# A change to a kernel

A Trainium2 kernel in raw Bass. Each change is traced through the code before it is run; then its result is given, and at the end why.

## The inputs

From the reference program:

~~~python
D_MODEL = 1024
BATCH = 1
SEQ = 256
DEPTH = 2
GRID_W = 64
CTX_LEN = 256
FNET_GROUPS = 4
FNET_GROUP_DIM = 128
FNET_WIDTH = FNET_GROUPS * FNET_GROUP_DIM
NA_HEADS = 8
NA_HEAD_DIM = 64
NA_WIDTH = NA_HEADS * NA_HEAD_DIM
NA_KH = 8
NA_KW = 16
NA_SCALE = NA_HEAD_DIM ** -0.5
MLA_HEADS = 8
MLA_Q_LORA = 256
MLA_KV_LORA = 128
MLA_NOPE_DIM = 64
MLA_ROPE_DIM = 32
MLA_V_DIM = 64
MLA_WIDTH = MLA_HEADS * MLA_V_DIM
MLA_SCALE = (MLA_NOPE_DIM + MLA_ROPE_DIM) ** -0.5
ATTN_BLOCK = 128
ROPE_BASE = 10000.0
N_BRANCH = 3
BRANCH_DIM = 512
FFN_HIDDEN = -(-8 * D_MODEL // (3 * 256)) * 256
NORM_EPS = 1e-5
DEEPNORM_ALPHA = (2 * DEPTH) ** 0.25
DEEPNORM_BETA = (8 * DEPTH) ** -0.25
IN_SIZES = (FNET_WIDTH, NA_WIDTH, NA_WIDTH, NA_WIDTH, MLA_Q_LORA, MLA_KV_LORA, MLA_ROPE_DIM, N_BRANCH * D_MODEL)
IN_DIM = int(sum(IN_SIZES))
IN_OFFSETS = [int(v) for v in np.cumsum(IN_SIZES)[:-1]]
N_MIXERS = 2
N_LAYERS_A = (DEPTH + N_MIXERS - 1) // N_MIXERS
LRU_WIDTH = D_MODEL
def setup_inputs(seed=0):
    out = dict(first_inputs(seed))
    for name, value in second_inputs(seed + 1).items():
        if name != "x":
            out[name + "_2"] = value
    return out
def setup_inputs(seed=0):
    import zlib
    import numpy as np
    out = dict(_drawn_inputs(seed))
    spreads = {}
    factors = {'c_ctx': 3.597,
     'b_mod': 3.173,
     'mla_q_norm_g': 8.0,
     'mla_kv_norm_g': 8.0,
     'w_qr': 4.685,
     'na_rpb': 8.0,
     'norm_mix_g_2': 3.459,
     'lru_b_y_2': 8.0,
     'lru_b_in_2': 6.433,
     'lru_conv_b_2': 5.9,
     'lru_b_a_2': 8.0,
     'lru_b_x_2': 8.0,
     'lru_b_out_2': 22.759,
     'norm_ffn_g_2': 3.703,
     'pool_scale_2': 4.201}
    for name, (base, spread) in spreads.items():
        noise = np.random.default_rng([zlib.crc32(name.encode()), seed]).standard_normal(out[name].shape)
        drawn = base * np.exp(spread * noise) if base else spread * noise
        out[name] = jnp.asarray(drawn.astype(out[name].dtype))
    for name, factor in factors.items():
        out[name] = (out[name] * factor).astype(out[name].dtype)
    return out
~~~

## The kernel

This version passes the check below. Parts that the changes do not touch are left out, as marked.

~~~python
from contextlib import ExitStack
import numpy as np
import concourse.bass as bass
from concourse import mybir
F32 = mybir.dt.float32
F32R = mybir.dt.float32r
ALU = mybir.AluOpType
ACT = mybir.ActivationFunctionType
AX = mybir.AxisListType
P = 128
D = 1024
KT = D // P
SEQ = 256
CTX = 256
TOK = SEQ + CTX
# ... lines 16 to 20 left out
LN_EPS = 1e-5
# ... lines 22 to 28 left out
SHIFT = 48
# ... lines 30 to 45 left out
def constants():
# ... lines 47 to 51 left out
    for half in range(2):
# ... lines 53 to 70 left out
    for half in range(2):
        rows = slice(half * P, half * P + P)
        at = C_DFT + 256 + half * SEQ
        t[:, at:at + SEQ] = np.cos(fn)[rows] * norm
        t[:, at + 512:at + 512 + SEQ] = -np.sin(fn)[rows] * norm
    for g, win in enumerate((2, 4, 8, 16)):
        behind = n[None, :] - n[:, None]
        mix = np.where((behind >= 0) & (behind < win), 1.0 / np.minimum(n + 1, win)[None, :], 0.0) - np.eye(SEQ)
        for half in range(2):
# ... lines 80 to 82 left out
class Quiet:
# ... lines 84 to 88 left out
class Counts:
    def __init__(self, eng, sems, own, dry=False):
        self.eng, self.sems, self.names, self.dry = eng, sems, own, dry
        self.start = {n: 0 for n in sems}
        self.count = {n: 0 for n in own}
        self.turn, self.stride = None, {}
        self.bank = {}
# ... lines 96 to 103 left out
    def at(self, name, further=0):
        return self.value(name, self.start[name] + further)
    def own(self, name):
        return self.value(name, self.count[name])
    def up(self, name, by=1):
        assert name in self.names, name
        self.count[name] += by
        return self.sems[name]
OWN = {
    "sp": ["pair0_loaded", "pair1_loaded", "tokens_loaded", "vectors_loaded", "chunk0_loaded", "chunk1_loaded",
           "chunk2_loaded", "chunk3_loaded", "side_loaded", "out_done"],
# ... lines 115 to 124 stand in the diff
    "pool": ["pool_done", "gated_done", "square_added"],
}
def build(nc, A, out, const):
    stack = ExitStack()
    offset = [16512]
    def sb(name, shape, dt=F32, at=None):
        size = 4
        for s in shape[1:]:
# ... lines 133 to 142 left out
        def at(shift):
            return [both[:, j * n + shift:(j + 1) * n + shift].rearrange("p (k t) -> p k t", k=rows) for j in range(2)]
# ... lines 145 to 164 left out
    def reg(name, at, shape, dt=F32):
        return sb(name, shape, dt, at=REG + 4 * at)
# ... lines 167 to 203 left out
    GB = reg("GB", 0, [P, KT, SEQ])
    XR = reg("XR", 2048, [P, KT, 260])
    XC = reg("XC", 4128, [P, KT, SEQ])
    LA = reg("LA", 6176, [P, KT, SEQ])
    LT = reg("LT", 8224, [P, KT, SEQ])
    GI = reg("GI", 10272, [P, KT, SEQ])
# ... lines 210 to 214 left out
    sem = {n: stack.enter_context(nc.semaphore(n)) for names in OWN.values() for n in names}
    Y8H, Y8L = (YB[:, j * 4 * TOK + SHIFT:(j + 1) * 4 * TOK + SHIFT].rearrange("p (k n) -> p k n", k=KT) for j in range(2))
# ... lines 217 to 246 left out
    class Side:
        flip_at = 3
        def __init__(self, mat, chunk, per_turn=0):
            self.mat, self.chunk, self.per_turn = mat, chunk, per_turn
        def at(self, K):
            return self.chunk if not self.per_turn or K.turn is None else K.turn * self.per_turn + self.chunk
        def sp(self, e, K, j):
# ... lines 254 to 286 left out
        def dve(self, e, K, j):
            e.wait_ge(sem["side_turned"], K.at("side_turned", j + 1))
            c = self.at(K)
            name, first = bmod[self.mat]
            t, r = place[name]
            dyn = K.turn is not None and self.per_turn
            dst = MODT[:, self.mat, bass.ds(4 * c, 4), :] if dyn else MODT[:, self.mat, 4 * c:4 * c + 4, :]
            bias = VEC[:, t, bass.ds(4 * c + (r + first), 4)] if dyn else VEC[:, t, r + first + 4 * c:r + first + 4 * c + 4]
            ps = PS[5][:, 0:12].rearrange("p (q v) -> p q v", v=3)
            e.tensor_tensor(dst, ps, bias.unsqueeze(2).to_broadcast([P, 4, 3]), ALU.add) \
                .then_inc(K.up("side_added"), 1)
    class SideOnDve(Side):
        flip_at = 2
        def __init__(self, mat, chunk, per_turn=0, parts=((0, range(0, 3)), (1, range(3, KT)))):
            super().__init__(mat, chunk, per_turn)
            self.v = 0 if mat < 2 else 2
            self.parts = dict(parts)
        def pe_rows(self, e, K, j):
            pass
        def sums(self, e, K, m):
            for k in self.parts.get(m, ()):
# ... lines 308 to 310 left out
                    e.tensor_scalar(MODROW[:, :], SIDE[:, k, :], v, None, ALU.mult).then_inc(K.up("dve_done"), 1)
                    continue
                e.wait_ge(sem["dve_done"], K.own("dve_done"))
                last = k == KT - 1
                e.scalar_tensor_tensor(out=MODROW[:, :], in0=SIDE[:, k, :], scalar=v, in1=MODROW[:, :], op0=ALU.mult,
                                       op1=ALU.add).then_inc(K.up("side_summed" if last else "dve_done"), 1)
# ... lines 317 to 319 left out
            e.wait_ge(sem["dve_done"], K.own("dve_done"))
# ... lines 321 to 332 left out
        def dve(self, e, K, j):
            e.wait_ge(sem["side_turned"], K.at("side_turned", j + 1))
            c = self.at(K)
            name, first = bmod[self.mat]
            t, r = place[name]
            dyn = K.turn is not None and self.per_turn
            dst = MODT[:, self.mat, bass.ds(4 * c, 4), self.v] if dyn else MODT[:, self.mat, 4 * c:4 * c + 4, self.v]
            bias = VEC[:, t, bass.ds(4 * c + (r + first), 4)] if dyn else VEC[:, t, r + first + 4 * c:r + first + 4 * c + 4]
            e.tensor_tensor(dst, PS[5][:, 0:4], bias, ALU.add).then_inc(K.up("side_added"), 1)
    class Unit:
# ... lines 343 to 350 left out
        nxt = None
# ... lines 352 to 354 left out
        def __init__(self, w=None, cols=None, tokens=None, offs=None, rhs=None, rhs_count=KT, side=None, ready=None,
# ... lines 356 to 372 left out
        def sp(self, e, K):
# ... lines 374 to 382 left out
        def split_act(self, e, K, m, loads):
# ... lines 384 to 386 left out
            e.activation(SH[:, m, 0:kt, :], RAW[p][:, 0:kt, o:o + P], ACT.Copy).then_inc(K.up("weight_high"), 1)
        def split_dve(self, e, K, m):
            p = m // 2
            e.wait_ge(sem["weight_high"], K.at("weight_high", m + 1))
            kt, o = self.kt, self.offs[m]
            e.tensor_tensor(SL[:, m, 0:kt, :], RAW[p][:, 0:kt, o:o + P], SH[:, m, 0:kt, :].bitcast(F32),
                            ALU.subtract).then_inc(K.up("weight_low"), 1)
# ... lines 394 to 403 left out
        def pe(self, e, K):
            waited = -1
            for m, k in self.order():
# ... lines 407 to 427 left out
                if k == self.kt - 1:
                    ins.then_inc(K.up("products"), 1)
# ... lines 430 to 445 left out
        def act(self, e, K):
            for m in range(4):
                if self.mid and m == 2:
                    self.mid.act(e, K)
                e.wait_ge(sem["products"], K.at("products", self.freed(m)))
                self.read_act(e, K, m)
                if self.nxt:
                    self.nxt.split_act(e, K, m, 1 if self.loaded else 2)
        def dve(self, e, K):
            if self.side:
                self.side.sums(e, K, -1)
            for m in range(4):
# ... lines 458 to 463 left out
                e.wait_ge(sem["products"], K.at("products", m + 1))
# ... lines 465 to 467 left out
                if self.nxt:
                    self.nxt.split_dve(e, K, m)
                if self.side:
                    self.side.sums(e, K, m)
        def pool(self, e, K):
            pass
# ... lines 474 to 477 left out
    class Columns(Unit):
# ... lines 479 to 483 left out
    class Copied(Columns):
        read = "aaaa"
        def read_act(self, e, K, m):
            c0, c1 = self.wide(m)
            e.activation(self.dst(m), PS[m][:, 0:c1 - c0], self.func, scale=self.scale).then_inc(K.up("act_read"), 1)
    class Features(Copied):
        def read_act(self, e, K, m):
            e.wait_ge(sem["bias_done"], K.at("bias_done"))
            super().read_act(e, K, m)
    class Compressed(Copied):
        def wide(self, m):
            return self.tokens if m < 2 else (0, TOK)
    class Gelu(Copied):
        def read_act(self, e, K, m):
# ... lines 498 to 503 stand in the diff
                e.wait_ge(sem["products"], K.at("products", m + 1))
                self.nxt.split_act(e, K, m, 2)
        def act(self, e, K):
            for k in range(KT):
                e.activation(LA[:, k, :], LA[:, k, :], ACT.Exp, scale=DER[:, 6, k:k + 1]) \
                    .then_inc(K.up("decay_done"), 1)
            self.split_next(e, K, (0, 1))
            for k in range(KT):
                e.wait_ge(sem["one_minus_a2"], K.at("one_minus_a2", 4 * (k // 4) + 4))
                e.activation(LT[:, k, :], LT[:, k, :], ACT.Sqrt).then_inc(K.up("root_done"), 1)
            self.split_next(e, K, (2, 3))
            for m in range(4):
                self.read_act(e, K, m)
        def pool(self, e, K):
# ... lines 518 to 532 stand in the diff
                e.wait_ge(sem["decay_done"], K.at("decay_done", 4 * half + 4))
                e.tensor_tensor(XR[:, t, 0:SEQ], LA[:, t, :], LA[:, t, :], ALU.mult).then_inc(K.up("dve_done"), 1)
                e.wait_ge(sem["dve_done"], K.own("dve_done"))
                e.scalar_tensor_tensor(out=LT[:, t, :], in0=XR[:, t, 0:SEQ], scalar=1.0, in1=LT[:, t, :], op0=ALU.add,
# ... lines 537 to 546 stand in the diff
        def pe(self, e, K):
            for t in range(4):
                if t == 2 and self.side:
                    self.side.pe_rows(e, K, 0)
                reader, count = K.bank[t]
                e.wait_ge(sem[reader], K.value(reader, count))
                halves = [(0, 2), (2, 4)] if t == 0 else [(0, 4)]
                for m0, m1 in halves:
                    if t == 0:
# ... lines 556 to 562 left out
                ins.then_inc(K.up("products"), 1)
                K.bank[t] = ("act_read", K.s("act_read") + t + 1)
            if self.side:
                self.side.pe_turn(e, K, 0)
        def act(self, e, K):
            for m in range(4):
                e.wait_ge(sem["products"], K.at("products", m + 1))
                self.read_act(e, K, m)
            for m in range(4):
                self.nxt.split_act(e, K, m, 2)
        def read_act(self, e, K, m):
            e.activation(NV[:, m, :], PS[m][:, :], ACT.Copy).then_inc(K.up("act_read"), 1)
    class Branch(Columns):
        kt = 4
        read = "dddd"
        def read_dve(self, e, K, m):
# ... lines 579 to 581 left out
            e.wait_ge(sem["act_read"], K.at("act_read", -4 + m + 1))
# ... lines 583 to 588 left out
            e.tensor_tensor(acc, acc, tmp, ALU.add).then_inc(K.up("dve_done"), 1)
            e.wait_ge(sem["dve_done"], K.own("dve_done"))
            if self.b == 2:
                high, low = H_IN[self.layer]
                e.tensor_copy(high[:, i, c0:c1], acc).then_inc(K.up("dve_done"), 1)
                e.wait_ge(sem["dve_done"], K.own("dve_done"))
                e.tensor_tensor(low[:, i, c0:c1], acc, high[:, i, c0:c1].bitcast(F32), ALU.subtract) \
                    .then_inc(K.up("hidden_low"), 1)
    def stats_pool(e, K, first, tokens, mean):
        c0, c1 = tokens
        def total(t):
# ... lines 600 to 604 left out
            e.tensor_tensor(S1[:, c0:c1], so_far, X[:, t, c0:c1], ALU.add).then_inc(K.up("pool_done"), 1)
        def add_square(t):
            e.wait_ge(sem["tile_squared"], K.at("tile_squared", t + 1 if first else t - 2))
            if t > 1:
                e.wait_ge(sem["square_added"], K.own("square_added"))
            e.tensor_tensor(S2[:, c0:c1], S2[:, c0:c1], SQR[:, t % 2, c0:c1], ALU.add).then_inc(K.up("square_added"), 1)
# ... lines 611 to 616 left out
    class Residual(Columns):
# ... lines 618 to 628 left out
        def dve(self, e, K):
            if self.first and self.stats and K.turn is not None:
                e.wait_ge(sem["pool_done"], K.at("pool_done"))
                e.wait_ge(sem["tile_squared"], K.at("tile_squared"))
            if self.prep:
                self.prep(e, K)
            super().dve(e, K)
        def pool(self, e, K):
            if self.stats:
                stats_pool(e, K, self.first, self.tokens, self.mean)
        def read_act(self, e, K, m):
# ... lines 640 to 649 left out
            e.activation(to, X[:, t, c0:c1], ACT.Square).then_inc(K.up("tile_squared"), 1)
    class UpGated(Columns):
# ... lines 652 to 657 left out
        def read_act(self, e, K, m):
            if m < 2:
                c0, c1 = self.tokens
                e.wait_ge(sem["dve_read"], K.at("dve_read", m - 1))
                e.activation(SG[:, m, c0:c1], PS[m][:, 0:c1 - c0], ACT.Silu).then_inc(K.up("act_read"), 1)
        def read_dve(self, e, K, m):
# ... lines 664 to 668 left out
            e.wait_ge(sem["act_read"], K.at("act_read", j + 1))
# ... lines 670 to 672 left out
            e.tensor_copy(high[:, h, c0:c1], HT[:, j, c0:c1]).then_inc(K.up("dve_done"), 1)
            e.wait_ge(sem["dve_done"], K.own("dve_done"))
            e.tensor_tensor(low[:, h, c0:c1], HT[:, j, c0:c1], high[:, h, c0:c1].bitcast(F32), ALU.subtract) \
                .then_inc(K.up("hidden_low"), 1)
            e.wait_ge(sem["hidden_low"], K.own("hidden_low"))
    class UpSquared(Columns):
        read = "dddd"
        tokens = (0, SEQ)
        def read_act(self, e, K, m):
            e.activation(SG4[:, m, :], PS[m][:, 0:SEQ], ACT.Relu).then_inc(K.up("act_read"), 1)
        def read_dve(self, e, K, m):
            h = self.h0 + m
            e.wait_ge(sem["act_read"], K.at("act_read", m + 1))
# ... lines 686 to 690 left out
            e.tensor_copy(high[:, h, 0:SEQ], ht).then_inc(K.up("dve_done"), 1)
            e.wait_ge(sem["dve_done"], K.own("dve_done"))
            e.tensor_tensor(low[:, h, 0:SEQ], ht, high[:, h, 0:SEQ].bitcast(F32), ALU.subtract).then_inc(K.up("hidden_low"), 1)
# ... lines 694 to 703 left out
    class Norm:
        def __init__(self, tokens=(0, TOK), mean=True, write_x=True, to="a", eps=LN_EPS, stats=False, prep=None,
                     g=None, b=None, sc=None, sh=None, split=False,
                     summed=False, paired=False, home=1):
            self.tokens, self.mean, self.write_x, self.to, self.eps = tokens, mean, write_x, to, eps
            self.stats = stats
            self.summed, self.paired, self.home = summed, paired, home
            self.prep, self.g, self.b, self.sc, self.sh = prep, g, b, sc, sh
            self.split = split
        def sp(self, e, K):
# ... lines 714 to 733 left out
                e.wait_ge(sem["dve_done"], K.at("dve_done"))
# ... lines 735 to 743 left out
                e.wait_ge(sem["tile_squared"], K.at("tile_squared"))
# ... lines 745 to 748 left out
                    e.wait_ge(sem["tile_squared"], K.at("tile_squared"))
# ... lines 750 to 766 left out
                e.tensor_scalar(MU[:, c0:c1], PS[6][:, 0:n], 1.0 / D, None, ALU.mult).then_inc(K.up("dve_done"), 1)
                e.wait_ge(sem["dve_done"], K.own("dve_done"))
                e.tensor_tensor(var, MU[:, c0:c1], MU[:, c0:c1], ALU.mult).then_inc(K.up("dve_done"), 1)
                e.wait_ge(sem["dve_done"], K.own("dve_done"))
                e.scalar_tensor_tensor(out=var, in0=PS[7][:, 0:n], scalar=1.0 / D, in1=var, op0=ALU.mult,
                                       op1=ALU.subtract).then_inc(K.up("dve_done"), 1)
                e.wait_ge(sem["dve_done"], K.own("dve_done"))
# ... lines 774 to 781 left out
            e.wait_ge(sem["root_done"], K.at("root_done", 1))
# ... lines 783 to 789 left out
            e.wait_ge(sem["dve_done"], K.own("dve_done"))
# ... lines 791 to 799 left out
                    e.tensor_copy(high[:, k, c0:c1], a).then_inc(K.up("dve_done"), 1)
                    e.wait_ge(sem["dve_done"], K.own("dve_done"))
# ... lines 802 to 811 left out
                    e.tensor_tensor(t, X[:, k, c0:c1], MU[:, c0:c1], ALU.subtract).then_inc(K.up("dve_done"), 1)
                    e.wait_ge(sem["dve_done"], K.own("dve_done"))
# ... lines 814 to 847 left out
                        e.wait_ge(sem["dve_done"], K.at("dve_done"))
# ... lines 849 to 854 left out
        def pool(self, e, K):
            pass
    class Load:
        def sp(self, e, K):
# ... lines 859 to 861 left out
        def act(self, e, K):
            e.wait_ge(sem["x_turned"], K.at("x_turned"))
            if K.s("hidden_low"):
                e.wait_ge(sem["hidden_low"], K.at("hidden_low"))
            e.dma_start(DFT[:, 0:1280], const[:, C_DFT:C_DFT + 1280]).then_inc(K.up("constants_loaded", 16), 16)
    class LoadRpb(Load):
        def __init__(self, layer):
            self.layer = layer
        def act(self, e, K):
            e.wait_ge(sem["input_low"], K.at("input_low"))
            flat = A["na_rpb"].rearrange("l h a b -> (l h a b)")
            for r in range(2):
                first = flat.offset + self.layer * 3720 + 464 - (10 - r) * 31 - 15 - 63
                src = bass.AP(flat.tensor, first, [[1, GRID_W], [465, HEADS], [1, RPB_RUN]])
                e.dma_start(RPB[64 * r:64 * r + 64, :, :], src).then_inc(K.up("rpb_loaded", 16), 16)
    class LoadLatentWeights(Load):
        def __init__(self, layer):
            self.layer = layer
        def act(self, e, K):
            e.wait_ge(sem["side_rows"], K.at("side_rows"))
            w_uq, w_qr = (A[n][self.layer].rearrange("(k p) (h c) -> p k h c", p=P, h=HEADS) for n in ("w_uq", "w_qr"))
            for k in range(2):
                e.dma_start(W96[:, k, :, 0:64], w_uq[:, k]).then_inc(K.up("latent_w_loaded", 16), 16)
                e.dma_start(W96[:, k, :, 64:96], w_qr[:, k]).then_inc(K.up("latent_w_loaded", 16), 16)
            e.dma_start(WUK, A["w_uk"][self.layer]).then_inc(K.up("latent_w_loaded", 16), 16)
            e.dma_start(WUV, A["w_uv"][self.layer]).then_inc(K.up("latent_w_loaded", 16), 16)
    class LoadWindows(Load):
        def act(self, e, K):
            e.wait_ge(sem["hidden_low"], K.at("hidden_low"))
            src = const[:, C_POOL:C_ALL].rearrange("p (g t n) -> p g t n", g=4, t=2)
            e.dma_start(MIX[:, :, :, :], src).then_inc(K.up("constants_loaded", 16), 16)
    class Fourier:
        def __init__(self, streams):
            self.streams = streams
            self.high, self.low = Y_IN[2 - streams]
        def sp(self, e, K):
# ... lines 898 to 900 left out
            e.wait_ge(sem["act_read"], K.at("act_read", -4))
# ... lines 902 to 946 left out
        def dve(self, e, K):
            for s in range(self.streams):
                for gp in range(2):
                    e.wait_ge(sem["branch_high"], K.at("branch_high", 2 * s + gp + 1))
                    y = slice(2 * gp, 2 * gp + 2), slice(s * SEQ, (s + 1) * SEQ)
                    e.tensor_tensor(self.low[:, y[0], y[1]], PS[4 + gp][:, :].rearrange("p (g n) -> p g n", g=2),
                                    self.high[:, y[0], y[1]].bitcast(F32), ALU.subtract).then_inc(K.up("branch_low"), 1)
    class Bias:
        def sp(self, e, K):
            pass
        pe = act = pool = sp
        def dve(self, e, K):
            e.wait_ge(sem["rpb_loaded"], K.at("rpb_loaded"))
            e.wait_ge(sem["act_read"], K.at("act_read"))
            for h in range(HEADS):
                base = RPB[:, h, 0:RPB_RUN]
                skew = bass.AP(base.tensor, base.offset + RPB_RUN - 1, [list(base.ap[0]), [-31, 6], [-1, GRID_W]])
                win = CON[:, C_WIN:C_WIN + GRID_W].unsqueeze(1).to_broadcast([P, 6, GRID_W])
                e.tensor_tensor(BIAS[:, h, :, :], skew, win, ALU.min).then_inc(K.up("bias_done"), 1)
    class Attention:
# ... lines 967 to 969 left out
        def __init__(self, kind, streams):
            self.kind = kind
            self.high, self.low = Y_IN[2 - streams]
            self.steps = [(s, 2 * hp + j, qt) for s in range(streams) for hp in range(HEADS // 2) for qt in range(2)
                          for j in range(2)]
            self.pairs = len(self.steps) // 4
        def sp(self, e, K):
# ... lines 977 to 990 left out
        def pe(self, e, K):
            V = NV if self.kind == "na" else MV
            e.wait_ge(sem["act_read"], K.at("act_read"))
            if self.kind == "mla":
                e.wait_ge(sem["queries_copied"], K.at("queries_copied"))
                e.wait_ge(sem["rotated_done"], K.at("rotated_done"))
# ... lines 997 to 1020 left out
            def values(pair):
# ... lines 1022 to 1029 left out
                tiles = (c1 - c0) // P
# ... lines 1031 to 1096 left out
                    e.wait_ge(sem["dve_done"], K.own("dve_done"))
# ... lines 1098 to 1103 left out
                e.wait_ge(sem["dve_done"], K.own("dve_done"))
# ... lines 1105 to 1111 left out
            e.wait_ge(sem["bias_done"], K.own("bias_done"))
# ... lines 1113 to 1121 left out
    class LatentSquares(Load):
        def __init__(self, nq):
            self.nq = nq
        def act(self, e, K):
            nq = self.nq
            e.wait_ge(sem["act_read"], K.own("act_read"))
            for t in range(2):
                e.activation(SQ3[:, t, 0:nq], CQ[:, t, 0:nq], ACT.Square).then_inc(K.up("latent_squared"), 1)
            e.activation(SQ3[:, 2, :], CKV[:, :], ACT.Square).then_inc(K.up("latent_squared"), 1)
    class LatentNorm:
        def __init__(self, layer, nq):
            self.layer, self.nq = layer, nq
# ... lines 1134 to 1146 left out
        def act(self, e, K):
            nq = self.nq
            e.activation(SM[:, 8:9], ONES[:, 0:1], ACT.Sqrt).then_inc(K.up("act_done"), 1)
            e.wait_ge(sem["var_done"], K.at("var_done", 1))
            e.activation(RT[:, 0, 0:nq], RT[:, 0, 0:nq], ACT.Sqrt).then_inc(K.up("root_done"), 1)
            e.activation(RT[:, 1, :], RT[:, 1, :], ACT.Sqrt).then_inc(K.up("root_done"), 1)
# ... lines 1153 to 1159 left out
            e.tensor_tensor(KEYROPE[64:96, :], PS[5][64:96, 0:SEQ], SIN, ALU.mult).then_inc(K.up("dve_done"), 1)
            e.tensor_tensor(KR[64:96, 0:SEQ], KR[64:96, 0:SEQ], COS, ALU.mult).then_inc(K.up("dve_done"), 1)
            e.wait_ge(sem["dve_done"], K.own("dve_done"))
# ... lines 1163 to 1166 left out
            e.wait_ge(sem["root_done"], K.at("root_done", 2))
            e.reciprocal(RT[:, 0, 0:nq], RT[:, 0, 0:nq]).then_inc(K.up("dve_done"), 1)
            e.wait_ge(sem["dve_done"], K.own("dve_done"))
# ... lines 1170 to 1174 left out
            e.wait_ge(sem["dve_done"], K.own("dve_done"))
            e.scalar_tensor_tensor(out=CKV[:, :], in0=CKV[:, :], scalar=vec("mla_kv_norm_g", l), in1=RT[:, 1, :],
                                   op0=ALU.mult, op1=ALU.mult).then_inc(K.up("latent_normed"), 1)
    class Latent:
        def __init__(self, layer, nq):
            self.layer, self.nq = layer, nq
        def sp(self, e, K):
# ... lines 1182 to 1189 left out
            e.wait_ge(sem["latent_normed"], K.at("latent_normed"))
# ... lines 1191 to 1195 left out
                    e.wait_ge(sem["rotated_done"], K.at("rotated_done", j - 1))
# ... lines 1197 to 1221 left out
        def act(self, e, K):
            nq = self.nq
            for h in range(HEADS):
                e.wait_ge(sem["qkv_done"], K.at("qkv_done", 2 * h + 1))
                e.activation(Q96[0:96, h, 0:nq], PS[4 + 2 * (h % 2)][0:96, 0:nq], ACT.Copy, scale=MLA_SCALE) \
                    .then_inc(K.up("queries_copied"), 1)
            for t in range(4):
                e.wait_ge(sem["qkv_done"], K.at("qkv_done", 17 + t))
                e.activation(MV[:, t, :], PS[4 + 2 * (t % 2)][:, :], ACT.Copy).then_inc(K.up("queries_copied"), 1)
        def dve(self, e, K):
            e.wait_ge(sem["rotated_done"], K.own("rotated_done"))
            def rope(j):
# ... lines 1234 to 1238 left out
                e.tensor_tensor(t, rotated, sin, ALU.mult).then_inc(K.up("dve_done"), 1)
                e.tensor_tensor(q, q, cos, ALU.mult).then_inc(K.up("dve_done"), 1)
                e.wait_ge(sem["dve_done"], K.own("dve_done"))
                e.tensor_tensor(q, q, t, ALU.add).then_inc(K.up("rotated_done"), 1)
                e.wait_ge(sem["rotated_done"], K.own("rotated_done"))
            for h in range(HEADS):
                e.tensor_copy(K96[64:96, h, :], KR[64:96, :]).then_inc(K.up("rotary_copied"), 1)
# ... lines 1246 to 1251 left out
    class Opening:
# ... lines 1253 to 1255 left out
        def __init__(self, unit, norm):
            self.unit, self.norm = unit, norm
            unit.loaded = True
# ... lines 1259 to 1263 left out
        def sp(self, e, K):
# ... lines 1265 to 1268 left out
            e.wait_ge(sem["dve_done"], K.at("dve_done", 1))
# ... lines 1270 to 1274 left out
        def act(self, e, K):
            e.dma_start(CON[:, :], const[:, 0:C_KEEP]).then_inc(K.up("constants_loaded", 16), 16)
            e.wait_ge(sem["dve_done"], K.at("dve_done", 1))
            self.vectors(e, K, VECTORS[:13], "constants_loaded")
            for k in range(KT):
                if k in self.by_dve:
                    e.wait_ge(sem["dve_read"], K.at("dve_read", self.by_dve.index(k) + 1))
                else:
                    e.wait_ge(sem["x_turned"], K.at("x_turned", k + 1))
                    e.activation(X[:, k, :], PS[k % 4][:, :], ACT.Copy).then_inc(K.up("act_read"), 1)
                    e.wait_ge(sem["act_read"], K.own("act_read"))
                if k >= 3:
                    e.wait_ge(sem["dve_done"], K.at("dve_done", 4 + k - 2))
                to = NT[:, k % 2, :] if k else S2[:, :]
                e.activation(to, X[:, k, :], ACT.Square).then_inc(K.up("tile_squared"), 1)
            e.wait_ge(sem["copied_out"], K.at("copied_out", 4))
# ... lines 1291 to 1297 left out
        def pool(self, e, K):
            pass
        def dve(self, e, K):
# ... lines 1301 to 1304 left out
            def add_square(k):
                e.wait_ge(sem["tile_squared"], K.at("tile_squared", k + 1))
                if k > 1:
                    e.wait_ge(sem["dve_done"], K.own("dve_done"))
                e.tensor_tensor(S2[:, :], S2[:, :], NT[:, k % 2, :], ALU.add).then_inc(K.up("dve_done"), 1)
            for k in range(KT):
# ... lines 1311 to 1315 left out
                if 1 <= k < 4:
                    if k not in self.by_dve:
                        e.wait_ge(sem["act_read"], K.at("act_read", k + 1 - sum(d < k for d in self.by_dve)))
                    else:
                        e.wait_ge(sem["act_read"], K.at("act_read", 1))
                        e.wait_ge(sem["dve_read"], K.own("dve_read"))
                    if k > 1:
                        e.wait_ge(sem["copied_out"], K.own("copied_out"))
                    e.tensor_tensor(S1[:, :], X[:, 0, :] if k == 1 else S1[:, :], X[:, k, :], ALU.add) \
                        .then_inc(K.up("copied_out"), 1)
            add_square(KT - 1)
            e.wait_ge(sem["vectors_turned"], K.at("vectors_turned", 1))
            e.tensor_copy(VEC[:, :, :], PS[5][:, :].rearrange("p (t r) -> p t r", t=4)).then_inc(K.up("copied_out"), 1)
            e.wait_ge(sem["copied_out"], K.own("copied_out"))
# ... lines 1330 to 1335 left out
            def add(j):
                e.wait_ge(sem["side_turned"], K.at("side_turned", j + 1))
                bias = VEC[:, t, r + first + 4 * j:r + first + 4 * j + 4].unsqueeze(2).to_broadcast([P, 4, 3])
                e.tensor_tensor(MODT[:, 0, 4 * j:4 * j + 4, :], PS[5][:, 0:12].rearrange("p (q v) -> p q v", v=3), bias,
                                ALU.add).then_inc(K.up("side_added"), 1)
            e.wait_ge(sem["sums_done"], K.at("sums_done", 1))
            e.tensor_scalar(MU[:, :], PS[6][:, :], 1.0 / D, None, ALU.mult).then_inc(K.up("dve_done"), 1)
            e.wait_ge(sem["dve_done"], K.own("dve_done"))
            e.tensor_tensor(VAR[:, :], MU[:, :], MU[:, :], ALU.mult).then_inc(K.up("dve_done"), 1)
            e.wait_ge(sem["dve_done"], K.own("dve_done"))
            e.scalar_tensor_tensor(out=VAR[:, :], in0=PS[7][:, :], scalar=1.0 / D, in1=VAR[:, :], op0=ALU.mult,
                                   op1=ALU.subtract).then_inc(K.up("dve_done"), 1)
            e.wait_ge(sem["dve_done"], K.own("dve_done"))
            e.tensor_scalar(VAR[:, :], VAR[:, :], 0.0, LN_EPS, ALU.max, ALU.add).then_inc(K.up("var_done"), 1)
# ... lines 1350 to 1352 left out
            e.wait_ge(sem["root_done"], K.at("root_done", 1))
# ... lines 1354 to 1358 left out
            e.wait_ge(sem["dve_done"], K.own("dve_done"))
# ... lines 1360 to 1367 left out
        def pe(self, e, K):
            def copied(k):
                if k in self.by_dve:
                    e.wait_ge(sem["dve_read"], K.at("dve_read", self.by_dve.index(k) + 1))
                else:
                    e.wait_ge(sem["act_read"], K.at("act_read", k + 1 - sum(d < k for d in self.by_dve)))
# ... lines 1374 to 1403 left out
            e.wait_ge(sem["copied_out"], K.at("copied_out", 3))
# ... lines 1405 to 1407 left out
            e.wait_ge(sem["dve_done"], K.at("dve_done", 4 + KT - 1))
# ... lines 1409 to 1412 left out
                if j < 3:
                    rows_of(j + 1)
                turn(j)
            for b in range(3):
                K.bank[b] = ("act_read", K.s("act_read") + KT - len(self.by_dve))
            for j in (2, 3):
                K.bank[self.ROWS[j % 2]] = ("side_flipped", K.s("side_flipped") + j + 1)
            K.bank[5] = ("side_added", K.s("side_added") + 4)
# ... lines 1421 to 1446 stand in the diff
        pe = act = dve = sp
        def pool(self, e, K):
            e.wait_ge(sem["centred"], K.at("centred"))
            e.wait_ge(sem["side_added"], K.at("side_added"))
            e.tensor_tensor(DER[:, 8, :], vec("lru_b_out_2", 0, 8), mod(2, 2, 2), ALU.mult).then_inc(K.up("pool_done"), 1)
            e.wait_ge(sem["pool_done"], K.own("pool_done"))
            for k in range(KT):
                e.tensor_scalar(X[:, k, 0:SEQ], X[:, k, 0:SEQ], DER[:, 8, k:k + 1], None, ALU.add) \
                    .then_inc(K.up("pool_done"), 1)
    class Conv(Copied):
        def dve(self, e, K):
            if self.tile0 == 0:
                e.memset(XR[:, :, 0:3], 0.0).then_inc(K.up("dve_done"), 1)
            super().dve(e, K)
        def read_act(self, e, K, m):
            i = self.tile0 + m
            e.activation(XR[:, i, 3:3 + SEQ], PS[m][:, 0:SEQ], ACT.Identity, bias=vec("lru_b_in_2", i)) \
                .then_inc(K.up("act_read"), 1)
            if i == 0:
                e.wait_ge(sem["dve_done"], K.at("dve_done", 1))
            e.wait_ge(sem["act_read"], K.own("act_read"))
            e.activation(XC[:, i, :], XR[:, i, 0:SEQ], ACT.Identity, bias=vec("lru_conv_b_2", i),
                         scale=vec("lru_conv_w_2", i)).then_inc(K.up("tap_done"), 1)
        def read_dve(self, e, K, m):
            i = self.tile0 + m
            e.wait_ge(sem["tap_done"], K.at("tap_done", m + 1))
            xc = XC[:, i, :]
            for t in range(1, 4):
                e.scalar_tensor_tensor(out=xc, in0=XR[:, i, t:t + SEQ], scalar=vec("lru_conv_w_2", 8 * t + i),
                                       in1=xc, op0=ALU.mult, op1=ALU.add).then_inc(K.up("dve_done"), 1)
                e.wait_ge(sem["dve_done"], K.own("dve_done"))
            e.tensor_copy(Y8H[:, i, :], xc).then_inc(K.up("dve_done"), 1)
            e.wait_ge(sem["dve_done"], K.own("dve_done"))
            e.tensor_tensor(Y8L[:, i, :], xc, Y8H[:, i, :].bitcast(F32), ALU.subtract).then_inc(K.up("hidden_low"), 1)
    class Gates(Columns):
# ... lines 1482 to 1484 left out
        def pe(self, e, K):
            for p in range(2):
                for i in range(KT):
# ... lines 1488 to 1493 left out
                    else:
                        e.wait_ge(sem["act_read"], K.at("act_read", i + 1))
                    for k in range(2):
                        j = 2 * b + k
                        if p == 0 and c == 0:
                            e.wait_ge(sem["hidden_low"], K.at("hidden_low", j + 1 - KT))
# ... lines 1500 to 1503 left out
                    ins.then_inc(K.up("products"), 1)
            for i in range(KT):
                K.bank[i] = ("act_read", K.s("act_read") + KT + i + 1)
        def act(self, e, K):
            for p in range(2):
                for i in range(KT):
                    e.wait_ge(sem["products"], K.at("products", KT * p + i + 1))
                    e.activation((GI if p else LA)[:, i, :], PS[i][:, 0:SEQ], ACT.Sigmoid,
                                 bias=vec("lru_b_x_2" if p else "lru_b_a_2", i)).then_inc(K.up("act_read"), 1)
                for m in range(2):
                    self.nxt.split_act(e, K, 2 * p + m, 2)
                if p == 0:
                    e.wait_ge(sem["lambda_done"], K.at("lambda_done"))
                    e.wait_ge(sem["act_read"], K.own("act_read"))
# ... lines 1518 to 1521 left out
        def dve(self, e, K):
            for m in range(4):
                self.nxt.split_dve(e, K, m)
    class PoolMix(Residual):
# ... lines 1526 to 1529 left out
        def pe(self, e, K):
# ... lines 1531 to 1547 left out
            def tokens(g):
# ... lines 1549 to 1556 left out
                ins.then_inc(K.up("products"), 1)
# ... lines 1558 to 1565 left out
        def act(self, e, K):
            for g in range(4):
                e.wait_ge(sem["features_done"], K.at("features_done", g + 1))
                e.activation(BT[:, g, :, :], PS[4 + g][:, :].rearrange("p (t n) -> p t n", t=2), ACT.Copy) \
                    .then_inc(K.up("features_copied"), 1)
            for m in range(4):
                self.read_act(e, K, m)
                if m >= 1:
                    self.nxt.split_act(e, K, m - 1, 2)
            self.nxt.split_act(e, K, 3, 2)
        def dve(self, e, K):
            self.prep(e, K)
            for m in range(4):
                e.wait_ge(sem["products"], K.at("products", m + 1))
                self.read_dve(e, K, m)
                if m >= 2:
                    self.nxt.split_dve(e, K, m - 2)
            for m in (2, 3):
                self.nxt.split_dve(e, K, m)
# ... lines 1585 to 1590 left out
        def read_act(self, e, K, m):
# ... lines 1592 to 1597 left out
            e.activation(to.rearrange("p (j n) -> p j n", j=2), X[:, 2 * m:2 * m + 2, 0:SEQ], ACT.Square) \
                .then_inc(K.up("tile_squared"), 1)
        def pool(self, e, K):
            for m in range(1, 3):
                e.wait_ge(sem["tile_squared"], K.at("tile_squared", m + 1))
                if m > 1:
                    e.wait_ge(sem["square_added"], K.own("square_added"))
                e.tensor_tensor(S2[:, :], S2[:, :], SQR[:, m % 2, :], ALU.add).then_inc(K.up("square_added"), 1)
# ... lines 1606 to 1610 left out
    class Final:
# ... lines 1612 to 1615 left out
        def pool(self, e, K):
            pass
# ... lines 1618 to 1630 left out
            e.wait_ge(sem["tile_squared"], K.at("tile_squared"))
# ... lines 1632 to 1650 left out
        def dve(self, e, K):
# ... lines 1652 to 1654 left out
            e.wait_ge(sem["root_done"], K.at("root_done", 1))
# ... lines 1656 to 1658 left out
            for t in range(2):
                e.tensor_scalar(OUTS[:, t, 512:1024], PS[5 + 2 * t][:, :], SM[:, t:t + 1], None, ALU.mult) \
                    .then_inc(K.up("copied_out"), 1)
        def sp(self, e, K):
            for t in range(2):
                e.wait_ge(sem["copied_out"], K.at("copied_out", t + 1))
# ... lines 1665 to 1668 left out
    class LruConst:
        def sp(self, e, K):
# ... lines 1671 to 1677 left out
                e.wait_ge(sem["dve_done"], K.own("dve_done"))
# ... lines 1679 to 1695 left out
        def act(self, e, K):
            e.wait_ge(sem["lambda_done"], K.at("lambda_done", 1))
            e.activation(DER[:, 8, :], DER[:, 8, :], ACT.Exp, scale=-1.0).then_inc(K.up("silu_done"), 1)
    def prep_gains(gname, bname, row, alpha):
        def f(e, K):
            e.tensor_scalar(DER[:, 0, :], vec(gname, row, 8), alpha, None, ALU.mult).then_inc(K.up("dve_done"), 1)
            e.tensor_scalar(DER[:, 1, :], vec(bname, row, 8), alpha, None, ALU.mult).then_inc(K.up("dve_done"), 1)
# ... lines 1703 to 1718 left out
    def prep_gain(mat, chunk, streams):
        def f(e, K):
            e.wait_ge(sem["side_added"], K.own("side_added"))
            for s in range(streams):
                e.tensor_scalar(DER[:, 4 + s, :], mod(mat, chunk, s), 1.0, None, ALU.add).then_inc(K.up("dve_done"), 1)
                e.wait_ge(sem["dve_done"], K.own("dve_done"))
        return f
    def prep_rms(gname, row, mat, chunk_sc):
        def f(e, K):
            e.wait_ge(sem["side_added"], K.own("side_added"))
            e.scalar_tensor_tensor(out=DER[:, 2, :], in0=mod(mat, chunk_sc, 2), scalar=1.0,
                                   in1=vec(gname, row, 8), op0=ALU.add, op1=ALU.mult).then_inc(K.up("dve_done"), 1)
            e.wait_ge(sem["dve_done"], K.own("dve_done"))
# ... lines 1732 to 1735 left out
        e.wait_ge(sem["dve_done"], K.own("dve_done"))
    seq = []
# ... lines 1738 to 1750 left out
    for l in range(2):
# ... lines 1752 to 1764 left out
        seq.append(Copied(w=wi[l], rhs=A_IN[l], cols=(1024, 1280), side=next_side(it), dst=lambda m: NK[:, m, :]))
# ... lines 1766 to 1783 left out
        seq += [Latent(l, N), Attention("mla", streams)]
        seq += [gate(2, 0), branch(2, 0), gate(2, 1), branch(2, 1)]
        for half in range(2):
            seq.append(Residual(w=A["w_out"][l], cols=(half * 512, half * 512 + 256), tokens=tok, rhs=H_IN[l],
                                ready=("hidden_low", True), late=4 if half == 0 else 0, side=next_side(it), tile0=4 * half, first=half == 0,
                                scale=lambda s, i: DER[:, 4 + s, i:i + 1], prep=prep_gain(l, 2, streams) if half == 0 else None))
        seq.append(Norm(tokens=tok, home=l, g=lambda k: DER[:, 0, k:k + 1], b=lambda k: DER[:, 1, k:k + 1],
# ... lines 1791 to 1802 left out
        seq += [up_gated(l, tok, 2048 + 256 * u, 2 * u, 0, hosted[u], by_k=u == 0) for u in range(3)]
        seq += [down(16, 6, half, 0, hosted[3 + half], False) for half in range(2)]
        body = [up_gated(l, tok, 256 * u, 2 * u, 1024, SideOnDve(3, u, 6) if l == 0 else None) for u in range(4)]
        body += [down(0, 8, half, 8, SideOnDve(3, 4 + half, 6, DOWN_PARTS) if l == 0 else None, True) for half in range(2)]
        seq.append(("loop", 2, body))
        final = l == 1
        seq.append(Norm(tokens=tok, g=lambda k: DER[:, 0, k:k + 1], b=lambda k: DER[:, 1, k:k + 1],
# ... lines 1810 to 1816 left out
    def mlp(layer):
# ... lines 1818 to 1822 left out
                           tile0=4 * half, first=half == 0, stats=last, mean=False, rhs_count=8,
                           late=0 if half else 4,
                           scale=lambda s, i: mod(2 + layer, 5, 2, i)) for half in range(2)]
            return units
        seq.extend(part(0, 0, True))
        seq.append(("loop", 2, part(8, 8, False)))
        seq.extend(part(24, 0, False, True))
    seq.append(LoadWindows())
    seq.append(rms("norm_mix_g_2", 0, 2, 0, summed=True))
# ... lines 1832 to 1840 stand in the diff
    seq.append(rms("norm_ffn_g_2", 0, 2, 3))
    mlp(0)
    seq.append(rms("norm_mix_g_2", 8, 3, 0))
    seq.append(PoolMix(w=A["pool_w_2"][0], tokens=lat, mean=False, prep=prep_pool, scale=lambda s, i: DER[:, 3, i:i + 1]))
    seq.append(rms("norm_ffn_g_2", 8, 3, 3, paired=True))
    mlp(1)
    seq.append(Final())
    groups = []
    for s in seq:
# ... lines 1850 to 1854 left out
    for a, b in zip(units, units[1:]):
        a.nxt = b
    write_programs(groups, sem, nc, stack)
ENGINES = ("sp", "act", "dve", "pe", "pool")
def program_of(section, engine):
    return {"sp": section.sp, "act": section.act, "dve": section.dve, "pe": section.pe, "pool": section.pool}[engine]
# ... lines 1861 to 1863 left out
def count_signals(groups, sems):
# ... lines 1865 to 1867 left out
    for gi, (turns, sections) in enumerate(groups):
        begin = dict(now)
        for si, section in enumerate(sections):
# ... lines 1871 to 1883 left out
def write_programs(groups, sems, nc, stack):
    starts, strides, banks = count_signals(groups, sems)
    def program(engine, eng):
        K = Counts(eng, sems, OWN[engine])
        for gi, (turns, sections) in enumerate(groups):
# ... lines 1889 to 1944 left out
~~~

## The check

Each version is built for the chip and then run in the instruction-level simulator with its race detector on. The run must end, and the outputs must be finite and agree with the reference within bounds. A version can fail by a data race, a semaphore race, a deadlock, NaN or inf, wrong values, a read of memory that it has not written, or a refusal by the build. The simulator fills memory that was never written with NaN and refuses most reads of bytes that still belong to an earlier tile.

## Change 1, to the kernel above

~~~diff
--- before.py
+++ after.py
@@ -115,10 +115,10 @@
     "act": ["weight_high", "act_read", "act_done", "x_normed", "modulated", "root_done",
             "exp_done", "turned_copied", "branch_high", "features_copied", "queries_copied", "constants_loaded",
             "rpb_loaded", "latent_w_loaded", "latent_squared", "silu_done", "last_squared", "normed_squared", "decay_done",
-            "tap_done", "tile_squared"],
+            "tap_done", "tile_squared", "out_high"],
     "dve": ["weight_low", "dve_read", "side_summed", "side_flipped", "side_added", "dve_done", "centred", "input_low", "one_minus_a2", "scanned",
             "max_done", "probs_ready", "branch_low", "keys_copied", "hidden_low", "var_done",
-            "rotary_copied", "rotated_done", "lambda_done", "bias_done", "latent_normed", "copied_out"],
+            "rotary_copied", "rotated_done", "lambda_done", "gated_out", "bias_done", "latent_normed", "copied_out"],
     "pe": ["products", "squares_added", "side_rows", "side_turned", "sums_done", "scores_done", "probs_turned",
            "values_done", "features_done", "tokens_done", "squares_summed", "qkv_done", "rotary_done", "x_turned",
            "vectors_turned"],
@@ -498,6 +498,18 @@
             i = self.tile0 + m
             e.activation(GB[:, i, :], PS[self.bank0 + m][:, 0:SEQ], ACT.Gelu_apprx_tanh, bias=vec("lru_b_y_2", i)) \
                 .then_inc(K.up("act_read"), 1)
+    def gated_out(e, K, half):
+        t = slice(4 * half, 4 * half + 4)
+        e.tensor_tensor(XC[:, t, :], XC[:, t, :], GB[:, t, :], ALU.mult).then_inc(K.up("gated_out"), 1)
+    def low_out(e, K, half):
+        t = slice(4 * half, 4 * half + 4)
+        e.wait_ge(sem["out_high"], K.at("out_high", 1))
+        e.tensor_tensor(Y8L[:, t, :], XC[:, t, :], Y8H[:, t, :].bitcast(F32), ALU.subtract) \
+            .then_inc(K.up("hidden_low", 4), 4)
+    def high_out(e, K, half):
+        t = slice(4 * half, 4 * half + 4)
+        e.wait_ge(sem["gated_out"], K.at("gated_out", 1 - half))
+        e.activation(Y8H[:, t, :], XC[:, t, :], ACT.Copy).then_inc(K.up("out_high"), 1)
     class GeluLru(Gelu):
         def split_next(self, e, K, tiles):
             for m in tiles:
@@ -518,15 +530,16 @@
             for k in range(KT):
                 e.wait_ge(sem["act_read"], K.at("act_read", k - 7))
                 e.tensor_tensor(GI[:, k, :], GI[:, k, :], XC[:, k, :], ALU.mult).then_inc(K.up("gated_done"), 1)
-        def scan(self, e, K, half):
-            t = slice(4 * half, 4 * half + 4)
-            e.wait_ge(sem["root_done"], K.at("root_done", 4 * half + 4))
-            e.wait_ge(sem["gated_done"], K.at("gated_done", 4 * half + 4))
+        def scan(self, e, K):
+            e.wait_ge(sem["root_done"], K.at("root_done", 4))
+            e.wait_ge(sem["gated_done"], K.at("gated_done", 4))
+            t = slice(0, 4)
             e.tensor_tensor(GI[:, t, :], GI[:, t, :], LT[:, t, :], ALU.mult).then_inc(K.up("dve_done"), 1)
             e.wait_ge(sem["dve_done"], K.own("dve_done"))
-            for k in range(4 * half, 4 * half + 4):
+            for k in range(4):
                 e.tensor_tensor_scan(XC[:, k, :], LA[:, k, :], GI[:, k, :], 0.0, ALU.mult, ALU.add) \
                     .then_inc(K.up("scanned"), 1)
+            e.wait_ge(sem["scanned"], K.own("scanned"))
         def dve(self, e, K):
             for half in range(2):
                 t = slice(4 * half, 4 * half + 4)
@@ -537,10 +550,9 @@
                                        op1=ALU.mult).then_inc(K.up("one_minus_a2", 4), 4)
             for m in (0, 1):
                 self.nxt.split_dve(e, K, m)
-            self.scan(e, K, 0)
+            self.scan(e, K)
             for m in (2, 3):
                 self.nxt.split_dve(e, K, m)
-            self.scan(e, K, 1)
     class Values(Columns):
         read = "aaaa"
         hold = True
@@ -1421,26 +1433,39 @@
             for b in (6, 7):
                 K.bank[b] = ("var_done", K.s("var_done") + 1)
     DIMS = {1: "a -> a", 2: "a b -> (a b)", 3: "a b c -> (a b c)"}
+    class GeluOut(Gelu):
+        def act(self, e, K):
+            high_out(e, K, 0)
+            super().act(e, K)
+        def dve(self, e, K):
+            e.wait_ge(sem["products"], K.at("products"))
+            e.wait_ge(sem["act_read"], K.at("act_read"))
+            gated_out(e, K, 0)
+            e.wait_ge(sem["root_done"], K.at("root_done"))
+            e.wait_ge(sem["gated_done"], K.at("gated_done"))
+            t = slice(4, 8)
+            e.tensor_tensor(GI[:, t, :], GI[:, t, :], LT[:, t, :], ALU.mult).then_inc(K.up("dve_done"), 1)
+            low_out(e, K, 0)
+            for m in (0, 1):
+                self.nxt.split_dve(e, K, m)
+            e.wait_ge(sem["dve_done"], K.own("dve_done"))
+            for k in range(4, 8):
+                e.tensor_tensor_scan(XC[:, k, :], LA[:, k, :], GI[:, k, :], 0.0, ALU.mult, ALU.add) \
+                    .then_inc(K.up("scanned"), 1)
+            e.wait_ge(sem["scanned"], K.own("scanned"))
+            e.wait_ge(sem["act_read"], K.at("act_read", 4))
+            gated_out(e, K, 1)
+            for m in (2, 3):
+                self.nxt.split_dve(e, K, m)
     class LruOut:
-        def __init__(self, half, products):
-            self.tiles = range(4 * half, 4 * half + 4)
-            self.half, self.products = half, products
         def sp(self, e, K):
             pass
-        pe = act = sp
-        def pool(self, e, K):
-            for j, k in enumerate(self.tiles):
-                e.wait_ge(sem["scanned"], K.at("scanned", k - 7))
-                e.wait_ge(sem["act_read"], K.at("act_read", j - 3))
-                e.tensor_tensor(XC[:, k, :], XC[:, k, :], GB[:, k, :], ALU.mult).then_inc(K.up("gated_done"), 1)
+        pe = pool = sp
+        def act(self, e, K):
+            high_out(e, K, 1)
         def dve(self, e, K):
-            e.wait_ge(sem["products"], K.at("products", -self.products))
-            for j, k in enumerate(self.tiles):
-                e.wait_ge(sem["gated_done"], K.at("gated_done", j + 1))
-                e.tensor_copy(Y8H[:, k, :], XC[:, k, :]).then_inc(K.up("dve_done"), 1)
-                e.wait_ge(sem["dve_done"], K.own("dve_done"))
-                e.tensor_tensor(Y8L[:, k, :], XC[:, k, :], Y8H[:, k, :].bitcast(F32), ALU.subtract) \
-                    .then_inc(K.up("hidden_low"), 1)
+            e.wait_ge(sem["products"], K.at("products"))
+            low_out(e, K, 1)
     class LruBias:
         def sp(self, e, K):
             pass
@@ -1832,9 +1857,9 @@
     conv = [Conv(rhs=A_IN[1], w=A["lru_w_in_2"][0], cols=(half * 512, half * 512 + 256), tokens=lat, tile0=4 * half,
                  ready=("input_low", True), by_k=half == 0) for half in range(2)]
     gelu = [kind(rhs=A_IN[1], w=A["lru_w_y_2"][0], cols=(half * 512, half * 512 + 256), tokens=lat, tile0=4 * half)
-            for half, kind in enumerate((GeluLru, Gelu))]
+            for half, kind in enumerate((GeluLru, GeluOut))]
     gelu[1].bank0 = 4
-    seq += [LruBias(), conv[0], conv[1], Gates(), gelu[0], LruOut(0, 4), gelu[1], LruOut(1, 8)]
+    seq += [LruBias(), conv[0], conv[1], Gates(), gelu[0], gelu[1], LruOut()]
     seq += [Residual(w=A["lru_w_out_2"][0], cols=(half * 512, half * 512 + 256), tokens=lat, tile0=4 * half,
                      first=half == 0, mean=False, folded=half == 0, rhs=(Y8H, Y8L), ready=("hidden_low", True),
                      late=0 if half else 4, scale=lambda s, i: mod(2, 2, 2, i)) for half in range(2)]
~~~

### Trace

1. The hunks in order.
- OWN: ACT gains `out_high`, DVE gains `gated_out`.
- Three helpers: `gated_out` (DVE, XC *= GB over four tiles), `low_out` (DVE, writes Y8L, `hidden_low` by 4), `high_out` (ACT, writes Y8H, `out_high`).
- `GeluLru.scan` covers tiles 0-3 only and ends with a `scanned` wait. The call for half 1 goes.
- New `GeluOut`: its ACT runs `high_out(0)` first, and its DVE takes the gating of half 0, the scan of tiles 4-7, the gating of half 1 and the next unit's weight splits.
- `LruOut`: the pool program disappears, ACT does `high_out(1)`, DVE does `low_out(1)`.
- Sequence: GeluLru, GeluOut, LruOut, in place of Gelu units with an LruOut after each.

2. Names and construction. `GeluOut` derives from `Gelu`, which takes the same arguments. `LruOut()` no longer has an `__init__`, and the call passes nothing. `pe = pool = sp` and own `act`, `dve` supply all five programs that `program_of` asks for. Both new semaphores appear in OWN under the engine that raises them, so the assert in `up` holds. The printed OWN names stay below the 256 semaphores on the core, of which some are reserved. This closes.

3. Operand legality. `XC[:, t, :]`, `GB[:, t, :]` and `Y8H[:, t, :]` are four contiguous tiles of 256, all SBUF, starting at partition 0. `tensor_tensor` multiply and subtract are DVE work, and an ACT `Copy` into a high half is the form that `split_act` already uses for SH. Two SBUF inputs starting in one quadrant avoid the Vector engine hang that the Trainium skill's VectorE page describes. Nothing illegal appears.

4. Values of the new semaphores. GeluOut starts with `gated_out` = 0 and `out_high` = 0.
- `high_out(0)` waits `K.at("gated_out", 1 - 0)` = 1, raised by the first `gated_out`.
- `low_out(0)` waits `out_high` ≥ 0+1, raised by `high_out(0)`.
- LruOut starts with `gated_out` = 2 and `out_high` = 1. `high_out(1)` waits `1 - 1` further, so 2, which is the second gating. `low_out(1)` waits 1+1 = 2.
Each wait names the right increment, and each semaphore is raised by a single engine in program order.

5. First half of the gating: are XC tiles 0-3 and GB tiles 0-3 complete? The scans of tiles 0..3 raise `scanned`, and `e.wait_ge(sem["scanned"], K.own("scanned"))` follows on DVE before GeluOut begins. That wait matters, since the VectorE page says DVE order alone does not make a read after write safe. GB 0-3 comes from GeluLru's ACT reads, and `K.at("act_read")` at GeluOut's start covers them. The pool reads XC in `GI[:, k, :] * XC[:, k, :]`; the scan waits `gated_done` 4, so overwriting tiles 0-3 follows those reads.

6. Second half. The product GI[4:8] * LT[4:8] follows `root_done` and `gated_done` at the section start, meaning all eight of each. Its `dve_done` increment is awaited after `low_out(0)` and splits 0, 1; those raise `hidden_low` and `weight_low`, so `K.own("dve_done")` still names this multiply. Scans for k = 4, 5, 6, 7 write XC tiles 4-7 and read LA; the earlier `decay_done` waits at `4 * half + 4` put every exponent behind DVE. The scans overwrite XC 4-7 after the pool's eighth `gated_done`. Then the `scanned` wait, then `K.at("act_read", 4)`: four GeluOut reads raise exactly four, so GB 4-7 exists. `high_out` raises a separate semaphore and does not disturb that count.

7. Could ACT writing Y8H tiles 0-3 overtake a PE reader? The last reader of Y8 is Gates. GeluOut's DVE waits `products` at the section start, which is after Gates and GeluLru, then raises `gated_out`; ACT waits on that. So the order reaches ACT through the semaphore. Y8L tiles 0-3 are written later on the same DVE. GeluOut's PE still reads A_IN[1] meanwhile, and Conv half 0 also writes Y8 while Conv half 1 reads A_IN[1] in the version that passed, so the two ranges are distinct memory.

8. `low_out` reads XC written by `gated_out` on DVE. The path is gated_out → ACT copy → `out_high` → DVE, so both XC and Y8H are settled. For half 1 the same chain holds through LruOut. While ACT reads XC 0-3, the DVE product touches only GI and LT tiles 4-7; the scans of tiles 4-7 come after `low_out(0)`, which waits for `out_high`.

9. The readers of `hidden_low`. Eight increments become two of 4, so the total over GeluOut and LruOut is still 8. A Residual wait of the per-tile form printed in Gates (`j + 1 - KT`) would ask start-7 to start for tiles 0..7: the first four are met by the first +4, when tiles 0-3 are all written; the last four by the second. Unit's exact wait stands among the omitted lines, but coarser steps never report a tile early. Y8H is covered too, since each `low_out` comes after the ACT write.

10. Is the overridden `dve` missing a guard for SL? Unit.dve waits `products` m+1 before `split_dve(m)`, and GeluOut does not. `split_dve` waits `weight_high` at m+1. Unit.act raises it only after `K.at("products", self.freed(m))` and reading PS for tile m, so PE has finished with SL[:, m]. The four calls raise `weight_low` four times, as before. Gelu reads "aaaa", so no DVE read is lost, and no `side` is passed to either gelu unit.

11. Deadlock. ACT in GeluOut first waits for `gated_out`; DVE raises it after GeluLru's products and ACT reads, both earlier in ACT's queue. DVE then waits `out_high`, which ACT raises next. Splits 0 and 1 need `weight_high` 1 and 2 after ACT's first tiles; `act_read` 4 needs GeluOut's four products, whose low weights came from GeluLru's splits 0..3. Those splits precede GeluOut on DVE, and GeluLru's ACT produces their highs without waiting for GeluOut. ACT's loop of four tiles waits on nothing that DVE raises after `act_read` 4. The SP loading lines are left out; by the printed order the RAW slots that Residual's weights need were freed by GeluLru's splits. No cycle is visible.

12. The removed pool program took its waits on `scanned` and `act_read`. The pool's next printed work, `stats_pool`, waits `tile_squared`, raised by ACT after Residual products, which follow both `hidden_low` increments. LruBias's writes of X precede the `gated_done` increments on the same pool queue, and DVE still waits all eight of those.

13. Lifetime: GI, LA, LT for tiles 4-7 now live through GeluOut. Printed writers there touch GB tiles 4-7, XC, Y8 and weights only; GB at 0 to 2047 words is apart from LA, LT, GI. The allocation of SL and RAW is not printed.

14. Weighing. No fault was met. The riskiest access is ACT's write of Y8H tiles 0-3 during GeluOut, closed by DVE's `e.wait_ge(sem["products"], K.at("products"))` ahead of `gated_out`. The remaining doubt lies in omitted unit and loading lines. The forecast is a pass.

Verdict before the run: it passes the check (chance of passing: 88 in 100).

### Result

The version passed the check. It also gave the right result on a Trainium2 chip.

## Why change 1 passed

A near version deadlocked:

~~~text
DeadlockException: Deadlock detected!
simulate(): machine quiescent with 42 timeline(s) still parked — deadlock:
  core 0 I-17286: parked on SemWait { wait: SyncWait { sync_type: semaphore, id: 146, ant_name: Some("hidden_low"), wait_mode: sem_ge_imm, wait_value: Some(73), wait_reg: None }, receive_overhead_ns: 29 }
  core 0 I-17
~~~

From that version to this one:

~~~diff
--- before.py
+++ after.py
@@ -509,5 +509,5 @@
     def high_out(e, K, half):
         t = slice(4 * half, 4 * half + 4)
-        e.wait_ge(sem["gated_out"], K.at("gated_out", 1))
+        e.wait_ge(sem["gated_out"], K.at("gated_out", 1 - half))
         e.activation(Y8H[:, t, :], XC[:, t, :], ACT.Copy).then_inc(K.up("out_high"), 1)
     class GeluLru(Gelu):
~~~

The easiest place to break was a helper that serves two sections. `low_out` serves two as well, and its fixed `K.at("out_high", 1)` is right, because LruOut starts with `out_high` at 1. `high_out(e, K, 0)` runs in GeluOut, where `gated_out` starts at 0; `high_out(e, K, 1)` runs in LruOut, where both gatings are already counted and the start is 2. The line `K.at("gated_out", 1 - half)` therefore asks for 1 and then for 2, exactly the two increments that `gated_out(e, K, 0)` and `gated_out(e, K, 1)` make.

The near version had `K.at("gated_out", 1)`. Half 0 still waits for 1, but half 1 waits for 3, and no third increment exists. ACT stays parked, so `out_high` never reaches 2 and `low_out(e, K, 1)` stays parked on DVE. Its `.then_inc(K.up("hidden_low", 4), 4)` never comes. The message shows an instruction waiting for `hidden_low` at 73; likely that is the output projection waiting on this missing increment, though the message does not name the engine.

The other ordering holds too: DVE waits on `products` before gating half 0, so ACT's write of Y8H follows the Gates reads, and each `low_out` waits for ACT's copy. The rule comes from the code: `at` counts from the value at the section's start.

The trace in hindsight. Step 4 decided it: it recounted both starts and found the waits 1 and 2, the very values that the near version gets wrong for half 1. No step that the verdict rests on is false. Two details are loose: step 13's list of writers leaves out GeluOut's own product into GI tiles 4-7, which step 6 covers, and step 11 puts GeluLru's products in ACT's queue, though PE raises them and ACT only waits on them there. Step 10 leans on `freed(m)`, whose body is left out. Step 9 supposes the projection's wait from the one in Gates, step 11 leaves the SP loads open, step 12 does not see all of `stats_pool`, and step 13 lacks the SL and RAW allocation. The passing run, race detector on, settles these doubts for the simulator; the chip's right result is separate evidence for that run.

To carry over. When one helper with a wait counted from the section's start is called in two sections, recompute the start for each call: increments made in an earlier section are already in it, and a fixed further count can ask for one that never comes.
